# Splitting of the fill matmuls issued around the last row-tile normalisations (four_halved and begin)

A Trainium2 kernel in Tile, reviewed for correctness before it was run.

## The reference

~~~python
import jax, jax.numpy as jnp
from jax import lax
import numpy as np
D_MODEL = 1024
BATCH = 1
SEQ = 512
DEPTH = 1
D_MIX = D_MODEL
D_HGRN = D_MIX // 2
N_HGRN_HEADS = 4
HGRN_HEAD_DIM = D_HGRN // N_HGRN_HEADS
D_CONV = D_MIX - D_HGRN
N_CONV_GROUPS = 8
CONV_WIDTH = 31
D_FF = 2816
CHUNK = 64
ALPHA = (2.0 * DEPTH) ** 0.25
BETA = (8.0 * DEPTH) ** -0.25
LN_EPS = 1e-5
RMS_EPS = 1e-6
D_IN = 4 * D_HGRN + 2 * D_CONV
kernel_name = 'hgrn2_conformer_conv_hybrid_deepnorm'
def layer_norm(x, g, b):
    xf = x.astype(jnp.float32)
    mu = jnp.mean(xf, axis=-1, keepdims=True)
    var = jnp.mean(jnp.square(xf - mu), axis=-1, keepdims=True)
    y = (xf - mu) * lax.rsqrt(var + LN_EPS) * g.astype(jnp.float32) + b.astype(jnp.float32)
    return y.astype(x.dtype)
def swiglu(x, w_gate, w_up, w_down):
    return (jax.nn.silu(x @ w_gate) * (x @ w_up)) @ w_down
def hgrn2_chunkwise(q, k, v, log_f):
    B, T, H, dk = q.shape
    dv = v.shape[-1]
    n = T // CHUNK
    def to_chunks(a):
        a = a.astype(jnp.float32)
        return a.reshape(B, n, CHUNK, H, a.shape[-1]).transpose(1, 0, 3, 2, 4)
    qc, kc, vc, gc = to_chunks(q), to_chunks(k), to_chunks(v), to_chunks(log_f)
    causal = jnp.tril(jnp.ones((CHUNK, CHUNK), dtype=bool))[:, :, None]
    def step(S, inp):
        qi, ki, vi, gi = inp
        b = jnp.cumsum(gi, axis=-2)
        diff = b[..., :, None, :] - b[..., None, :, :]
        decay = jnp.exp(jnp.where(causal, diff, -jnp.inf))
        scores = jnp.einsum('bhtk,bhsk,bhtsk->bhts', qi, ki, decay)
        o_intra = jnp.einsum('bhts,bhsv->bhtv', scores, vi)
        o_inter = jnp.einsum('bhtk,bhkv->bhtv', qi * jnp.exp(b), S)
        b_last = b[..., -1:, :]
        S_new = S * jnp.exp(b_last[..., 0, :])[..., None] + jnp.einsum(
            'bhsk,bhsv->bhkv', ki * jnp.exp(b_last - b), vi)
        return S_new, o_intra + o_inter
    S0 = jnp.zeros((B, H, dk, dv), jnp.float32)
    _, o = lax.scan(step, S0, (qc, kc, vc, gc))
    return o.transpose(1, 0, 3, 2, 4).reshape(B, T, H * dv)
def setup_inputs(seed: int = 0) -> dict:
    key = jax.random.key(seed)
    ks = jax.random.split(key, 24)
    L = DEPTH
    def normal(k, shape, scale):
        return scale * jax.random.normal(k, shape, jnp.float32)
    return {
        'x': normal(ks[0], (BATCH, SEQ, D_MODEL), 1.0),
        'ffn1_w_gate': normal(ks[1], (L, D_MODEL, D_FF), D_MODEL ** -0.5),
        'ffn1_w_up': normal(ks[2], (L, D_MODEL, D_FF), D_MODEL ** -0.5),
        'ffn1_w_down': normal(ks[3], (L, D_FF, D_MODEL), BETA * D_FF ** -0.5),
        'ln1_g': 1.0 + normal(ks[4], (L, D_MODEL), 0.02),
        'ln1_b': normal(ks[5], (L, D_MODEL), 0.02),
        'w_in': normal(ks[6], (L, D_MODEL, D_IN), D_MODEL ** -0.5),
        'lb_logits': normal(ks[7], (L + 1, D_HGRN), 0.1),
        'hgrn_norm_g': 1.0 + normal(ks[8], (L, D_HGRN), 0.02),
        'conv_w': normal(ks[9], (L, CONV_WIDTH, 1, D_CONV), CONV_WIDTH ** -0.5),
        'conv_b': normal(ks[10], (L, D_CONV), 0.02),
        'conv_ln_g': 1.0 + normal(ks[11], (L, D_CONV), 0.02),
        'conv_ln_b': normal(ks[12], (L, D_CONV), 0.02),
        'w_out': normal(ks[13], (L, D_MIX, D_MODEL), BETA * D_MIX ** -0.5),
        'ln2_g': 1.0 + normal(ks[14], (L, D_MODEL), 0.02),
        'ln2_b': normal(ks[15], (L, D_MODEL), 0.02),
        'ffn2_w_gate': normal(ks[16], (L, D_MODEL, D_FF), D_MODEL ** -0.5),
        'ffn2_w_up': normal(ks[17], (L, D_MODEL, D_FF), D_MODEL ** -0.5),
        'ffn2_w_down': normal(ks[18], (L, D_FF, D_MODEL), BETA * D_FF ** -0.5),
        'ln3_g': 1.0 + normal(ks[19], (L, D_MODEL), 0.02),
        'ln3_b': normal(ks[20], (L, D_MODEL), 0.02),
    }
def reference(x, ffn1_w_gate, ffn1_w_up, ffn1_w_down, ln1_g, ln1_b, w_in, lb_logits,
              hgrn_norm_g, conv_w, conv_b, conv_ln_g, conv_ln_b, w_out, ln2_g, ln2_b,
              ffn2_w_gate, ffn2_w_up, ffn2_w_down, ln3_g, ln3_b):
    B, T, _ = x.shape
    lower_bounds = jnp.cumsum(jax.nn.softmax(lb_logits.astype(jnp.float32), axis=0), axis=0)
    for l in range(DEPTH):
        x = layer_norm(ALPHA * x + 0.5 * swiglu(x, ffn1_w_gate[l], ffn1_w_up[l], ffn1_w_down[l]),
                       ln1_g[l], ln1_b[l])
        proj = x @ w_in[l]
        q, f_raw, i_val, g_out, conv_val, conv_gate = jnp.split(
            proj, [D_HGRN, 2 * D_HGRN, 3 * D_HGRN, 4 * D_HGRN, 4 * D_HGRN + D_CONV], axis=-1)
        lb = lower_bounds[l]
        f = lb + (1.0 - lb) * jax.nn.sigmoid(f_raw.astype(jnp.float32))
        k = 1.0 - f
        log_f = jnp.log(f)
        def heads(a):
            return a.reshape(B, T, N_HGRN_HEADS, HGRN_HEAD_DIM)
        o = hgrn2_chunkwise(heads(q), heads(k), heads(i_val), heads(log_f))
        oh = o.reshape(B, T, N_HGRN_HEADS, HGRN_HEAD_DIM)
        oh = oh * lax.rsqrt(jnp.mean(jnp.square(oh), axis=-1, keepdims=True) + RMS_EPS)
        o_a = (oh.reshape(B, T, D_HGRN) * hgrn_norm_g[l].astype(jnp.float32)
               * jax.nn.sigmoid(g_out.astype(jnp.float32))).astype(x.dtype)
        u = conv_val * jax.nn.sigmoid(conv_gate)
        c = lax.conv_general_dilated(
            u, conv_w[l], window_strides=(1,), padding=[(CONV_WIDTH - 1, 0)],
            dimension_numbers=('NWC', 'WIO', 'NWC'), feature_group_count=D_CONV) + conv_b[l]
        o_b = jax.nn.silu(layer_norm(c, conv_ln_g[l], conv_ln_b[l]))
        mix = jnp.concatenate([o_a, o_b], axis=-1) @ w_out[l]
        x = layer_norm(ALPHA * x + mix, ln2_g[l], ln2_b[l])
        x = layer_norm(ALPHA * x + 0.5 * swiglu(x, ffn2_w_gate[l], ffn2_w_up[l], ffn2_w_down[l]),
                       ln3_g[l], ln3_b[l])
    return x
_first_inputs = setup_inputs
def setup_inputs(seed=0):
    import zlib
    import numpy as np
    out = dict(_first_inputs(seed))
    spreads = {}
    factors = {'ln1_g': 2.702,
     'lb_logits': 3.186,
     'hgrn_norm_g': 47.264,
     'conv_b': 6.686,
     'conv_ln_g': 38.674,
     'conv_ln_b': 38.649,
     'ln2_g': 2.838,
     'ln2_b': 2.844,
     'ln3_g': 8.046,
     'ln3_b': 8.36,
     'ln1_b': 4.415}
    for name, (base, spread) in spreads.items():
        noise = np.random.default_rng([zlib.crc32(name.encode()), seed]).standard_normal(out[name].shape)
        drawn = base * np.exp(spread * noise) if base else spread * noise
        out[name] = __import__('jax').numpy.asarray(drawn.astype(out[name].dtype))
    for name, factor in factors.items():
        out[name] = (out[name] * factor).astype(out[name].dtype)
    return out
_narrow_inputs = setup_inputs
def setup_inputs(seed=0):
    out = dict(_narrow_inputs(seed))
    wider = {'hgrn_norm_g': 4.28, 'conv_ln_g': 4.29, 'conv_ln_b': 4.29, 'ln3_g': 3.2, 'ln3_b': 3.19}
    for name, times in wider.items():
        mean = out[name].mean()
        out[name] = (mean + times * (out[name] - mean)).astype(out[name].dtype)
    return out
_drawn_inputs = setup_inputs
def setup_inputs(seed=0):
    import zlib
    import numpy as np
    out = dict(_drawn_inputs(seed))
    spreads = {}
    factors = {}
    for name, (base, spread) in spreads.items():
        noise = np.random.default_rng([zlib.crc32(name.encode()), seed]).standard_normal(out[name].shape)
        drawn = base * np.exp(spread * noise) if base else spread * noise
        out[name] = __import__('jax').numpy.asarray(drawn.astype(out[name].dtype))
    for name, factor in factors.items():
        out[name] = (out[name] * factor).astype(out[name].dtype)
    return out
~~~

## The kernel before

This version passed the check below.

Parts that the change does not touch are left out, as marked.

~~~python
from collections import deque
from itertools import chain
import concourse.bass as bass
import concourse.tile as tile
from concourse import mybir
from concourse._compat import with_exitstack
from concourse.masks import make_identity
F32 = mybir.dt.float32
BF16 = mybir.dt.bfloat16
F32R = mybir.dt.float32r
U8 = mybir.dt.uint8
AF = mybir.ActivationFunctionType
ALU = mybir.AluOpType
PSUM = bass.MemoryType.PSUM
P = 128
T = 512
D = 1024
FF = 2816
NT = T // P
NK = D // P
NF = FF // P
NP = NF // 2
PLAIN = ((0, 0), (0, 1), (1, 0))
H = T // 2
NH = 4
NC = 4
CW = 31
ALPHA = 2.0 ** 0.25
LN_EPS = 1e-5
RMS_EPS = 1e-6
MASKED = (1, 2, 4, 8)
COPIED = (16, 32, 64)
V_LB, V_CB, V_CG, V_CBB, V_CW = 0, 8, 12, 16, 20
V_N = V_CW + NC * CW
PE = mybir.EngineType.PE
SLOTS, AHEAD = 6, 4
PAIR_BANKS, FFN_ACCS = (((0, 2), (1, 3)), ((4, 6), (5, 7))), ((4, 5, 6, 7), (0, 1, 2, 3))
MM3, IDLE = 0.65, (2.6, 1.9)
IDLE_RUNS = 9
NORM_WAITS = (1.3, 6.2)
@with_exitstack
def decoder_layer(ctx, tc, x_tok, x_q, w_first, vec, bcast, ng, w_gu1, w_d1, w_i, w_g, w_col, w_o, w_gu2, w_d2, out):
    nc = tc.nc
    const = ctx.enter_context(tc.tile_pool(name="const", bufs=1))
    act = ctx.enter_context(tc.tile_pool(name="act", bufs=1))
    parts = ctx.enter_context(tc.tile_pool(name="parts", bufs=SLOTS))
    raws = ctx.enter_context(tc.tile_pool(name="raws", bufs=2))
    small = ctx.enter_context(tc.tile_pool(name="small", bufs=4))
    banks = ctx.enter_context(tc.tile_pool(name="banks", bufs=1, space=PSUM))
    def bank(i, *shape):
        return banks.tile([P, *(shape or (512,))], F32, tag=f"bank{i}", name=f"bank{i}")
# ... lines 52 to 62 left out
    def pair_of_parts():
        return (parts.tile([P, 1024], F32R, tag="whi", name="whi"), parts.tile([P, 1024], F32R, tag="wlo", name="wlo"))
    def fetch(src, shape, lo_engine):
        raw = raws.tile([P, 1024], F32, tag="raw", name="raw")
# ... lines 67 to 71 left out
    class Quad:
        def __init__(self, src):
            self.src, self.of = src, {}
            self.raw = raws.tile([P, 4, 512], F32, tag="raw", name="raw")
# ... lines 76 to 87 left out
        def pieces(self):
            raw = self.raw.rearrange("p a (b c) -> p (a b) c", c=2 * P)
            hi, lo = zip(*(pair_of_parts() for _ in range(2)))
            hi, lo = ([t.rearrange("p (a b) -> p a b", a=2) for t in ts] for ts in (hi, lo))
            for names, h, l in zip((("b11", "b12"), ("b21", "b22")), hi, lo):
                self.name(names, h, l)
            def load(half, a, b):
                rows = slice(4 * half + a, 4 * half + b)
                nc.sync.dma_start(out=raw[:, rows, :], in_=self.src[:, rows, :])
            def step(half, a, b):
                r = raw[:, 4 * half + a:4 * half + b, :].rearrange("p k (a m) -> p a k m", a=2)
# ... lines 99 to 104 left out
        def inner(self):
            raw = self.raw
            t13 = raws.tile([P, 2, 512], F32, tag="t13", name="t13", bufs=1)
            nc.vector.tensor_tensor(t13, raw[:, 1:3, :], raw[:, 0:2, :], op=ALU.subtract)
            self.both(("t1", "t3"), t13)
            hi = parts.tile([P, 1, 512], F32R, tag="w2hi", name="w2hi", bufs=2)
            lo = parts.tile([P, 1, 512], F32R, tag="w2lo", name="w2lo", bufs=2)
# ... lines 112 to 133 left out
    def unit():
        ahead(1 + AHEAD)
        return unit_now()
    tok, ch = (2, 512), (NK, P)
    plan_quads(w_gu1, 1)
    plan([w_d1[h, u] for h in range(2) for u in range(NP)], tok, nc.vector)
# ... lines 140 to 147 left out
    plan([w_d2[h, u] for h in range(2) for u in range(NP)], tok, nc.vector)
    def mm3(ps, lh, ll, rh, rl, first, last, **kw):
        nc.tensor.matmul(ps, lhsT=lh, rhs=rh, start=first, stop=False, **kw)
        nc.tensor.matmul(ps, lhsT=lh, rhs=rl, start=False, stop=False, **kw)
        nc.tensor.matmul(ps, lhsT=ll, rhs=rh, start=False, stop=last, **kw)
    def slot(tag, shape, dtype, name):
        return act.tile([P, *shape], dtype, tag=tag, name=name)
    xres = [act.tile([P, D], F32, name=f"xres{i}") for i in range(NT)]
    ident = const.tile([P, P], F32, name="ident")
    negh = const.tile([P, 1], F32, name="negh")
    vecs = const.tile([P, V_N], F32, name="vecs")
    lb = const.tile([P, NH], F32, name="lb")
    oml = const.tile([P, NH], F32, name="oml")
    masks = const.tile([P, len(MASKED), P], U8, name="masks")
    gb = []
    def load_gb(i, t):
        gb[:] = [t[:, 0, :], t[:, 1, :]]
        for j in range(2):
            nc.sync.dma_start(out=t[:, j, :], in_=bcast[2 * i + j:2 * i + j + 1, :].broadcast_to([P, D]))
    def rstd_of(square, eps, n):
        r = small.tile([P, n], F32, tag=f"rstd{n}", name="rstd")
        nc.vector.tensor_scalar(r, square, eps, None, op0=ALU.add)
        nc.gpsimd.tensor_tensor(r, r, negh.broadcast_to([P, n]) if n > 1 else negh, op=ALU.pow)
        return r
    def plain_operand():
        return (slot("xa0", (NK, T), F32R, "xh"), slot("xa1", (NK, T), F32R, "xl"))
    class Halves:
        def __init__(self):
            a = [slot(f"xa{i}", (4, 4, H), F32R, f"a{'hl'[i]}") for i in range(2)]
            b = [slot(f"xb{i}", (3, 4, H), F32R, f"b{'hl'[i]}") for i in range(2)]
            self.parts = a
            self.raw = [slot(t, (4, 2, H), F32, "xr") for t in ("v", "c")]
            at = {"a11": (a, 0), "a12": (a, 1), "a22": (a, 2), "a21": (a, 3), "s4": (a, 3),
                  "s1": (b, 0), "s2": (b, 1), "s3": (b, 2)}
            self.of = {n: (t[0][:, i], t[1][:, i]) for n, (t, i) in at.items()}
        def rows(self, k, kk=slice(None)):
            return [t[:, 1:3, kk] if k else t[:, 0:4:3, kk] for t in self.parts]
        def quarter(self, t, k):
            return self.raw[k][:, :, t]
        def part(self, n, raw):
            split(raw, *self.of[n], nc.vector)
        def sums(self):
            (r11, r12), (r21, r22) = ([self.quarter(t, k) for k in range(2)] for t in range(2))
            nc.vector.tensor_tensor(r22, r21, r22, op=ALU.add)
            nc.vector.tensor_tensor(r21, r11, r21, op=ALU.subtract)
            self.part("s3", r21)
            self.part("s1", r22)
            nc.vector.tensor_tensor(r11, r22, r11, op=ALU.subtract)
            self.part("s2", r11)
            nc.vector.tensor_tensor(r12, r12, r11, op=ALU.subtract)
        def last_sum(self):
            self.part("s4", self.quarter(0, 1))
    operand = []
    def transposed(i, b):
        xh, xl = operand
        for half in range(2):
            ps = bank(b + half, 4, P)
            for j in range(4):
                k = 4 * half + j
                nc.tensor.transpose(ps[:, j, :], xres[i][:, k * P:(k + 1) * P], ident)
            h = xh[:, 4 * half:4 * half + 4, i * P:(i + 1) * P]
            l = xl[:, 4 * half:4 * half + 4, i * P:(i + 1) * P]
            nc.scalar.copy(h, ps)
            nc.vector.tensor_tensor(l, ps, h.bitcast(F32), op=ALU.subtract)
    def transposed_halves(i, b):
        x = operand[0]
        t, sl = i // 2, slice(i % 2 * P, (i % 2 + 1) * P)
        for half in range(2):
            ps = bank(b + half, 4, P)
            for j in range(4):
                k = 4 * half + j
                nc.tensor.transpose(ps[:, j, :], xres[i][:, k * P:(k + 1) * P], ident)
            h, l = (y[:, :, sl] for y in x.of[f"a{t + 1}{half + 1}"])
            nc.scalar.copy(h, ps)
            nc.vector.tensor_tensor(l, ps, h.bitcast(F32), op=ALU.subtract)
            nc.scalar.copy(x.quarter(t, half)[:, :, sl], ps)
        if i == NT - 1:
            x.sums()
    def run(steps):
        for _ in steps:
            pass
    def weave(main, fill):
        owed = 0.0
        for idle in main:
            owed += idle
            while owed > 0.0:
                t = next(fill, None)
                if t is None:
                    owed = 0.0
                    break
                owed -= t
    def rows_out(ks, per, lhs, accs, factor, late, finish, follow=(), before=lambda u: None, then=lambda: None):
        n_units = len(ks) // per
        stats = [small.tile([P, n, 6], F32, tag=f"stats{n}", name="stats") for n in [2] * (NT - 1) + [4]]
        def part(ps, u, hi, lo, i, cols=slice(0, 512), fresh=False):
            for j in range(per):
                n = per * u + j
                h, l = lhs(ks[n])
                mm3(ps, h[:, i * P:(i + 1) * P], l[:, i * P:(i + 1) * P],
                    hi[:, j, cols], lo[:, j, cols], n == 0 or fresh and j == 0, n == len(ks) - 1)
        def add(ps, i, a, b, last=True):
            z = xres[i][:, a:b]
            nc.vector.scalar_tensor_tensor(z, ps, factor, z, op0=ALU.mult, op1=ALU.add)
            n = 256 if i == NT - 1 else 512
            for c in range(a, b, n) if last else ():
                nc.vector.bn_stats(stats[i][:, c // n, :], xres[i][:, c:c + n])
        def norm(i):
            gain, bias = gb
            mv = small.tile([P, 2], F32, tag="mv", name="mv")
            nc.vector.bn_aggr(mv, stats[i])
            r = rstd_of(mv[:, 1:2], LN_EPS / ALPHA ** 2, 1)
            for c in range(2):
                s = slice(c * 512, (c + 1) * 512)
                nc.vector.scalar_tensor_tensor(xres[i][:, s], xres[i][:, s], mv[:, 0:1], gain[:, s],
                                               op0=ALU.subtract, op1=ALU.mult)
            for c in range(2):
                s = slice(c * 512, (c + 1) * 512)
                nc.vector.scalar_tensor_tensor(xres[i][:, s], xres[i][:, s], r, bias[:, s],
                                               op0=ALU.mult, op1=ALU.add)
        acc = [bank(b) for b in accs[0]]
        with tc.manual_schedule(engines={PE}):
            for u in range(n_units):
                before(u)
                hi, lo = unit()
                for i in range(NT):
                    part(acc[i], u, hi, lo, i)
        for i in range(NT):
            add(acc[i], i, 0, 512)
        acc = [bank(b) for b in accs[1]]
        for u in range(n_units - late):
            hi, lo = unit()
            for i in range(NT):
                part(acc[i], u, hi, lo, i)
        then()
        ahead(late)
        kept = [(u, *unit_now()) for u in range(n_units - late, n_units)]
        ahead(SLOTS - late)
        with tc.manual_schedule(engines={PE}):
            left = deque()
            for i in range(NT):
                for n, (u, hi, lo) in enumerate(kept if i < NT - 1 else kept[:-1]):
                    part(acc[i], u, hi, lo, i)
                    if n == 0 and i >= 2 and left:
                        left.popleft()()
                if i < NT - 1:
                    add(acc[i], i, 512, 1024)
                else:
                    part(acc[i][:, 0:256], *kept[-1], i, slice(0, 256))
                    add(acc[i][:, 256:512], i, 768, 1024, False)
                    add(acc[i][:, 0:256], i, 512, 768)
                    ps = bank(accs[1][i - 1], 256)
                    part(ps, *kept[-1], i, slice(256, 512), True)
                    ahead(SLOTS)
                    add(ps, i, 768, 1024)
                norm(i)
                left.append(finish(i))
            follow = iter(follow)
            for wait in NORM_WAITS:
                while wait > 0.0 and (t := next(follow, None)) is not None:
                    wait -= t
                left.popleft()()
            run(follow)
    def four_halved(pp, banks):
        ahead(4)
        us = [unit_now() for _ in range(4)]
        xh, xl = operand
        pp.extend(bank(b) for b in banks)
        for t in range(2):
            sl = slice(256 * t, 256 * (t + 1))
            for ps, (hi, lo) in zip(pp, us):
                for k in range(NK):
                    mm3(ps[:, sl], hi[:, k, :], lo[:, k, :], xh[:, k, sl], xl[:, k, sl], k == 0, k == NK - 1)
                    yield MM3 / 2
        ahead(AHEAD)
    SEVEN = {"p1": ("a11", "b11"), "p2": ("a12", "b21"), "p3": ("s4", "b22"), "p4": ("a22", "t4"),
             "p5": ("s1", "t1"), "p6": ("s2", "t2"), "p7": ("s3", "t3")}
    def product(ps, x, w, n, first=True):
        xn, wn = SEVEN[n]
        (xh, xl), (wh, wl) = x.of[xn], w[wn]
        for k in range(4):
            for j, (l, r) in enumerate(((wh, xh), (wh, xl), (wl, xh))):
                nc.tensor.matmul(ps, lhsT=l[:, k, :], rhs=r[:, k, :], start=first and k == 0 and j == 0,
                                 stop=k == 3 and j == 2, skip_group_check=True)
            yield MM3 / 2
    class Pair:
        def __init__(self, bb, work):
            self.a, self.b = (bank(i, 2, H) for i in bb)
            self.work = work
        def steps(self, x, w, ns):
            a, b, work = self.a, self.b, self.work
            for n in ns:
                ps = {"p1": a[:, 0], "p2": a[:, 0], "p6": a[:, 1],
                      "p7": b[:, 0], "p4": b[:, 0], "p5": b[:, 1], "p3": b[:, 1]}[n]
                yield from product(ps, x, w, n, n in ("p1", "p5", "p6", "p7"))
                if n in ("p1", "p7", "p5"):
                    nc.scalar.copy(work[:, {"p1": 0, "p7": 1, "p5": 2}[n]], ps)
                    if n == "p5":
                        nc.vector.tensor_tensor(work[:, 1], work[:, 1], work[:, 2], op=ALU.add)
                elif n == "p6":
                    nc.vector.tensor_tensor(work[:, 0], a[:, 1], work[:, 0], op=ALU.add)
                    nc.vector.tensor_tensor(work[:, 3], work[:, 0], work[:, 1], op=ALU.add)
        def sums(self):
            u = self.work[:, 0]
            twice = bass.AP(tensor=u.tensor, offset=u.offset, ap=[list(u.ap[0]), [0, 2], [1, H]])
            nc.vector.tensor_tensor(self.work[:, 1:3], self.b, twice, op=ALU.add)
    USUAL, LAST = ("p7", "p1", "p4", "p5", "p2", "p6", "p3"), ("p1", "p7", "p2", "p4", "p5", "p6", "p3")
    def work_tile():
        return small.tile([P, 4, H], F32, tag="work", name="work", bufs=2)
    def tile_parts(w, l, k):
        return (t[:, k % 4, :] for t in w[f"b{k // 4 + 1}{l + 1}"])
    def plain(banks, x, ws):
        for ps, (w, l) in zip(banks, ((w, l) for w in ws for l in range(2))):
            for k in range(NK):
                xh, xl = x.rows(k // 4, k % 4)
                mm3(ps, *tile_parts(w, l, k), xh, xl, k == 0, k == NK - 1)
                yield MM3
    def begin(begun, x, banks):
        ahead(4)
        ws = [unit_now() for _ in range(2)]
        begun.extend(bank(i, 2, H) for i in banks)
        for t in range(2):
            for ps, (w, l) in zip(begun, ((w, l) for w in ws for l in range(2))):
                for k in range(NK):
                    xh, xl = x.of[f"a{t + 1}{k // 4 + 1}"]
                    mm3(ps[:, t], *tile_parts(w, l, k), xh[:, k % 4], xl[:, k % 4], k == 0, k == NK - 1)
                    yield MM3 / 2
        ahead(AHEAD)
    def ffn(x, begun, gb_i, finish, follow=(), then=lambda: None, later=lambda: None):
        with tc.tile_pool(name="ffn", bufs=1) as fp:
            slots = ["h2", "h3", "v", "c", "h4", "h5"]
            hs = []
            def eight(i, shape, dtype, name):
                if slots[i] in ("v", "c"):
                    return slot(slots[i], shape, dtype, name)
                return fp.tile([P, *shape], dtype, tag=slots[i], name=name)
            def h_of(f):
                if f % 2 == 0:
                    hs.append(eight(f // 2, (1 if f == NP - 1 else 2, 4, H), F32, "h"))
                return hs[f // 2][:, f % 2]
            h = []
            def gate_up(s, pr):
                g = h[-1]
                pr.sums()
                if s == 0:
                    nc.scalar.activation(g[:, 0], pr.a[:, 0], AF.Silu)
                    nc.scalar.activation(g[:, 1:4], pr.work[:, 1:4], AF.Silu)
                else:
                    nc.vector.tensor_tensor(g[:, 0], pr.a[:, 0], g[:, 0], op=ALU.mult)
                    nc.vector.tensor_tensor(g[:, 1:4], g[:, 1:4], pr.work[:, 1:4], op=ALU.mult)
            def plain_gate_up(s, banks):
                g = h[-1].rearrange("p (l t) c -> p l t c", l=2)
                for l in range(2):
                    if s == 0:
                        nc.scalar.activation(g[:, l], banks[l], AF.Silu)
                    else:
                        nc.vector.tensor_tensor(g[:, l], banks[l], g[:, l], op=ALU.mult)
            with tc.manual_schedule(engines={PE}):
                h.append(h_of(0))
                for s in range(2):
                    plain_gate_up(s, begun[2 * s:2 * s + 2])
                first = True
                for f in range(1, NP):
                    h.append(h_of(f))
                    for s in range(2):
                        ahead(3)
                        w = unit_now()
                        ahead(3)
                        bb = PAIR_BANKS[f % 2][s]
                        if (f, s) in PLAIN:
                            got = [bank(i, 2, H) for i in bb]
                            run(plain(got, x, [w]))
                            plain_gate_up(s, got)
                            continue
                        pr = Pair(bb, work_tile() if s else h[f])
                        for n in USUAL if f < NP - 1 else LAST:
                            run(pr.steps(x, w, (n,)))
                            if first and n == "p1":
                                x.last_sum()
                                first = False
                        gate_up(s, pr)
            places, hp = {}, {}
            def place(f):
                if f == 0:
                    return (small.tile([P, 1024], F32R, tag="work", name="hh", bufs=2),
                            raws.tile([P, 1024], F32R, tag="t13", name="hl", bufs=1))
                if f <= 4:
                    if f % 2:
                        places[f] = slot(f"xa{f // 2}", (2, 2, 1024), F32R, "hp")
                        t = places[f][:, 0]
                    else:
                        t = places[f - 1][:, 1]
                elif f <= 6:
                    t = slot(f"xb{f - 5}", (2, 1024), F32R, "hp")
                else:
                    t = eight(f - 7, (2, 1024), F32R, "hp")
                return (t[:, 0], t[:, 1])
            def parts_of(f):
                hp[f] = place(f)
                split(h[f].rearrange("p a b -> p (a b)"), *hp[f], nc.vector)
            def before(u):
                if u == 0:
                    parts_of(0)
                if u + 1 < NP:
                    parts_of(u + 1)
                if u == 2:
                    later()
                if u + 1 == NP - 1:
                    load_gb(gb_i, fp.tile([P, 2, D], F32, tag="h4", name="gb"))
            def lhs(n):
                f, l = divmod(n, 2)
                return tuple(y[:, l * T:(l + 1) * T] for y in hp[f])
            rows_out(range(NF), 2, lhs, FFN_ACCS, 0.5 / ALPHA, 4, finish, follow, before, then)
    x1 = Halves()
    with tc.tile_pool(name="first", bufs=1) as fst:
        one = fst.tile([P, 1], F32, name="one")
        nc.vector.memset(one, 0.0)
        nc.scalar.activation(one, one, AF.Exp)
        idle = fst.tile([P, T], BF16, name="idle")
        nc.vector.memset(idle, 0.0)
        ps = bank(7)
        for _ in range(IDLE_RUNS):
            nc.tensor.matmul(ps, lhsT=idle[:, 0:P], rhs=idle, start=True, stop=True)
        pieces = [Quad(w_first[s]) for s in range(2)]
        w0 = [q.of for q in pieces]
        pieces = [q.pieces() for q in pieces]
        for half, a, b in ((0, 0, 1), (0, 1, 2), (0, 2, 3), (0, 3, 4), (1, 0, 2), (1, 2, 4)):
            raw = x1.raw[half][:, a:b]
            nc.sync.dma_start(out=raw, in_=x_q[half, :, a:b])
            for load, _ in pieces:
                load(half, a, b)
            xh, xl = x1.rows(half, slice(a, b))
            split(raw.rearrange("p k t c -> p t k c"), xh, xl, nc.vector)
            for _, step in pieces:
                step(half, a, b)
        begun = [bank(i, 2, H) for i in range(4)]
        for k in range(NK):
            xh, xl = x1.rows(k // 4, k % 4)
            for ps, (w, l) in zip(begun, ((w, l) for w in w0 for l in range(2))):
                mm3(ps, *tile_parts(w, l, k), xh, xl, k == 0, k == NK - 1)
        ahead(2)
        x1.sums()
        ahead(3)
        make_identity(nc, ident)
        nc.gpsimd.memset(negh, -0.5)
        nc.sync.dma_start(out=vecs, in_=vec)
        l0, l1 = vecs[:, V_LB:V_LB + NH], vecs[:, V_LB + NH:V_LB + 2 * NH]
        mx = fst.tile([P, NH], F32, name="mx")
        e = fst.tile([P, 2, NH], F32, name="e")
        nc.vector.tensor_tensor(mx, l0, l1, op=ALU.max)
        nc.vector.tensor_tensor(e[:, 0, :], l0, mx, op=ALU.subtract)
        nc.vector.tensor_tensor(e[:, 1, :], l1, mx, op=ALU.subtract)
        nc.scalar.activation(e, e, AF.Exp)
        nc.vector.tensor_tensor(mx, e[:, 0, :], e[:, 1, :], op=ALU.add)
        nc.vector.reciprocal(mx, mx)
        nc.vector.tensor_tensor(lb, e[:, 0, :], mx, op=ALU.mult)
        nc.vector.tensor_scalar(oml, lb, -1.0, 1.0, op0=ALU.mult, op1=ALU.add)
    def make_masks():
        scratch = small.tile([P, 4, H], F32, tag="work", name="mf", bufs=2).rearrange("p a b -> p (a b)")
        ones, mf = scratch[:, 0:P], scratch[:, P:2 * P]
        nc.gpsimd.memset(ones, 1.0)
        for n, m in enumerate(MASKED):
            nb = P // (2 * m)
            pat = mf.rearrange("p (b h m) -> p b h m", b=nb, h=2)
            nc.gpsimd.affine_select(out=pat, in_=ones.rearrange("p (b h m) -> p b h m", b=nb, h=2),
                                    pattern=[[-2 * m, nb], [0, 2], [0, m]], compare_op=ALU.is_ge,
                                    fill=0.0, base=0, channel_multiplier=1)
            nc.gpsimd.affine_select(out=pat, in_=pat,
                                    pattern=[[2 * m, nb], [0, 2], [0, m]], compare_op=ALU.is_ge,
                                    fill=0.0, base=m - 1, channel_multiplier=-1)
            nc.gpsimd.affine_select(out=pat, in_=pat,
                                    pattern=[[0, nb], [1, 2], [0, m]], compare_op=ALU.is_gt,
                                    fill=0.0, base=0, channel_multiplier=0)
            if n == 0:
                nc.gpsimd.tensor_tensor(mf, mf, ident, op=ALU.add)
            nc.gpsimd.tensor_copy(masks[:, n, :], mf)
    def later():
        make_masks()
        for i in range(NT):
            nc.sync.dma_start(out=xres[i], in_=x_tok[i])
    def after(transpose, b):
        def finish(i):
            return lambda: transpose(i, b)
        return finish
    def lazily(make, *args):
        yield from make(*args)
    conv_first = []
    def next_operand(make):
        operand[:] = make()
    ffn(x1, begun, 0, after(transposed, 4), four_halved(conv_first, (6, 7, 0, 1)),
        lambda: next_operand(plain_operand), later)
    xh, xl = operand
    with tc.tile_pool(name="mix", bufs=1) as mp:
        fq = mp.tile([P, NH, T], F32, name="fq")
        m0, m1 = (slot(f"xb{i}", (3072,), F32, f"m{i}") for i in range(2))
        qk = [m0[:, 0:2048].rearrange("p (a h t) -> p a h t", a=2, h=2), mp.tile([P, 2, 2, T], F32, name="qk1")]
# ... lines 543 to 547 left out
        ngb = parts.tile([P, 512], F32, tag="w2lo", name="ngb", bufs=2)
        diag = [parts.tile([P, NT, P], F32, tag="w2hi", name=f"diag{i}", bufs=2) for i in range(2)]
        totals = raws.tile([P, 2, 512], F32, tag="t13", name="totals", bufs=1)
        ss = mp.tile([P, NH, NT], F32, name="ss")
# ... lines 552 to 556 left out
        def next_bank():
            turn[0] ^= 1
            return bank(6 + turn[0])
        def rows(evac):
            ahead(4)
            us = [unit_now() for _ in range(4)]
            for i in range(NT):
                ps = next_bank()
                for u, (hi, lo) in enumerate(us):
                    for j in range(2):
                        k = 2 * u + j
                        mm3(ps, xh[:, k, i * P:(i + 1) * P], xl[:, k, i * P:(i + 1) * P],
                            hi[:, j, :], lo[:, j, :], k == 0, k == NK - 1)
                        yield MM3
                if i == NT - 1:
                    ahead(AHEAD)
                evac(i, ps)
        def cols(evac):
            hi, lo = unit()
            ps = next_bank()
            for k in range(NK):
                mm3(ps, hi[:, k, :], lo[:, k, :], xh[:, k, :], xl[:, k, :], k == 0, k == NK - 1)
                yield MM3
            evac(ps)
        def value(i, ps):
# ... lines 582 to 585 left out
        def forget_query(h):
            def forget(ps):
                s = small.tile([P, T], F32, tag="work", name="sg", bufs=2)
# ... lines 589 to 592 left out
            def query(ps):
                p2 = ps.rearrange("p (t two) -> p t two", two=2)
                nc.scalar.copy(qk[h // 2][:, 0, h % 2, :].rearrange("p (t two) -> p t two", two=2)[:, :, 0], p2[:, :, 0])
                if h % 2 == 0:
                    odd.append(mp.tile([P, 2, NT, 2, 64], F32, tag="odd", name="odd"))
                nc.scalar.copy(odd[-1][:, h % 2, :, 0, :], p2[:, :, 1].rearrange("p (g t) -> p g t", g=NT))
            return chain(cols(forget), cols(query))
        us, odd = {}, []
        def gate_of(n, pg):
            s = small.tile([P, T], F32, tag="work", name="sg", bufs=2)
            nc.scalar.activation(s, pg, AF.Sigmoid)
            us[n] = mp.tile([P, T + CW - 1], F32, tag=f"u{n}", name="u")
            nc.gpsimd.memset(us[n][:, 0:CW - 1], 0.0)
            return s
        def value_of(n, s, pv):
            nc.vector.tensor_tensor(us[n][:, CW - 1:], pv, s, op=ALU.mult)
        def gated(n):
            got = []
            yield from cols(lambda ps: got.append(gate_of(n, ps)))
            yield from cols(lambda ps: value_of(n, got[0], ps))
        def convolve(ns):
            accs = {n: bank(2 + n % 2) for n in ns}
            for n in ns:
                nc.scalar.activation(accs[n], us[n][:, 0:T], AF.Identity, bias=vecs[:, V_CB + n:V_CB + n + 1],
                                     scale=vecs[:, V_CW + n * CW:V_CW + n * CW + 1])
            for j in range(1, CW):
                for n in ns:
                    w = V_CW + n * CW + j
                    nc.vector.scalar_tensor_tensor(accs[n], us[n][:, j:j + T], vecs[:, w:w + 1], accs[n],
                                                   op0=ALU.mult, op1=ALU.add)
            for n in ns:
                nc.scalar.copy(c[:, n, :], accs[n])
        nbank = {0: (4, 0), 1: (5, 1)}
        def scores(hp):
# ... lines 627 to 636 left out
            def select(h, ps, n, m, k):
                r = slice(0, P - (m if m > 2 else 0))
                mask = masks[:, n:n + 1, :].broadcast_to([P, NT, P])
                nc.vector.copy_predicated(halved(diag[h], m, k)[r], halved(mask, m, k)[r],
                                          ps.rearrange("p g (b m) -> p g b m", m=m)[r])
            yield IDLE[hp]
            both = banks_of()
            for h, ps in enumerate(both):
# ... lines 645 to 663 left out
            nc.vector.tensor_tensor(q4[..., 1], w0[..., 0], t4[..., 0], op=ALU.mult)
            yield IDLE[hp]
            both = banks_of()
            for h, ps in enumerate(both):
# ... lines 668 to 676 left out
            for h, ps in enumerate(both):
                select(h, ps[:, :, 0:64], 0, 1, 1)
                select(h, ps[:, :, 64:128], 1, 2, 1)
            yield IDLE[hp]
            for n, m in enumerate(MASKED[2:] + COPIED + (128, 256), 2):
                both = banks_of()
# ... lines 683 to 709 left out
                for h, ps in enumerate(both):
# ... lines 711 to 718 left out
                    else:
                        nc.scalar.copy(off[h][:, P:5 * P], ps.rearrange("p a b -> p (a b)"))
                yield IDLE[hp]
        def values(hp):
            for h in range(2):
# ... lines 724 to 730 left out
                sq = small.tile([P, NT, P], F32, tag="work", name="sq", bufs=2)
# ... lines 732 to 746 left out
        def conv_norm():
            def forth(i):
# ... lines 749 to 751 left out
                stt = small.tile([P, 6], F32, tag="cst", name="cst")
                nc.vector.bn_stats(stt, ps.rearrange("p a b -> p (a b)"))
                mv = small.tile([P, 2], F32, tag="mv", name="mv")
                nc.vector.bn_aggr(mv, stt)
                r = rstd_of(mv[:, 1:2], LN_EPS, 1)
                cn = small.tile([P, 4, P], F32, tag="work", name="cn", bufs=2)
# ... lines 758 to 764 left out
            c0 = forth(0)
            yield
            c1 = forth(1)
            yield
            back(0, c0)
            yield
            c2 = forth(2)
            back(1, c1)
            yield
            c3 = forth(3)
            yield
            back(2, c2)
            yield
            back(3, c3)
            for n in range(NC):
# ... lines 780 to 787 left out
        with tc.manual_schedule(engines={PE}):
            fill = chain(gated(2), gated(3), rows(value))
            weave(scores(0), fill)
            run(fill)
# ... lines 792 to 796 left out
            ah = mp.tile([P, NH, T], F32R, tag="qk1", name="ah")
            al = [mp.tile([P, T + CW - 1], F32R, tag=f"u{h}", name=f"al{h}")[:, 0:T] for h in range(NH)]
            bh = mp.tile([P, NC, T], F32R, tag="fq", name="bh")
            bl = [parts.tile([P, T], F32R, tag="w2lo", name="bl0", bufs=2)]
            b12 = mp.tile([P, 2, T], F32R, tag="odd", name="bl1")
            bl += [b12[:, 0, :], b12[:, 1, :], mp.tile([P, T], F32R, name="bl3")]
            fill = rows(gate)
            norm = conv_norm()
            def both_norms():
                for n, idle in enumerate(scores(1)):
                    if n >= 3:
                        next(norm, None)
                    yield idle
            weave(both_norms(), fill)
            run(norm)
            values(1)
            run(fill)
        def gates_between(u):
            if u in (1, 2):
                norm_gate(u - 1, ((0, 1), (4, 5))[u - 1])
            elif u == 3:
                load_gb(1, gs.rearrange("p (j i) d -> p j (i d)", j=2))
        begun = []
        rows_out((4, 5, 6, 7, 0, 1, 2, 3), 2,
                 lambda k: (ah[:, k, :], al[k]) if k < NH else (bh[:, k - NH, :], bl[k - NH]),
                 ((2, 3, 6, 7), (0, 1, 4, 5)), 1.0 / ALPHA, 4, after(transposed_halves, 6),
                 lazily(lambda: begin(begun, operand[0], (2, 3, 0, 1))),
                 before=gates_between, then=lambda: next_operand(lambda: [Halves()]))
    def store(i):
# ... lines 826 to 828 left out
        return lambda: None
    ffn(operand[0], begun, 2, store)
def kernel(**inputs):
    import numpy as np
# ... lines 833 to 841 left out
    def down_pairs(w):
        return w.reshape(2, NP, P, 2, 512).transpose(3, 1, 2, 0, 4).reshape(2, NP, P, 1024)
    def rows(w):
        return w.reshape(4, 2, P, 512).transpose(0, 2, 1, 3).reshape(4, P, 1024)
    x = a["x"][0]
    w_in = a["w_in"][0]
    wq, wf, wi, wg, wv, wc = (w_in[:, 512 * i:512 * (i + 1)] for i in range(6))
    both = np.stack([wc.reshape(D, NC, P), wv.reshape(D, NC, P)], 2).reshape(D, D)
    col = np.concatenate([wf, wq, both], 1).reshape(NK, P, 16, P).transpose(2, 1, 0, 3).reshape(16, P, NK * P)
    per = lambda v: v.reshape(-1, P).T
    vec = np.concatenate(
        [per(a["lb_logits"].reshape(-1)), per(a["conv_b"]), per(a["conv_ln_g"]), per(a["conv_ln_b"]),
         a["conv_w"].reshape(CW, NC, P).transpose(2, 1, 0).reshape(P, NC * CW)], 1)
    first = np.stack([a["ffn1_w_gate"][0], a["ffn1_w_up"][0]]).reshape(2, NK, P, 2, NP, P)[:, :, :, :, 0]
    first = first.transpose(0, 2, 1, 3, 4).reshape(2, P, NK, 2 * P)
    arrays = {
        "x_tok": x.reshape(NT, P, D),
# ... lines 859 to 864 left out
        "w_d1": down_pairs(a["ffn1_w_down"][0]),
        "w_i": rows(wi),
        "w_g": rows(wg),
        "w_col": col,
        "w_o": down(a["w_out"][0], NC),
# ... lines 870 to 874 left out
    args = [nc.dram_tensor(n, v.shape, mybir.dt.from_np(v.dtype), kind="ExternalInput").ap() for n, v in arrays.items()]
    res = nc.dram_tensor("out", (T, D), F32, kind="ExternalOutput").ap()
# ... lines 877 to 881 left out
~~~

## The change

While the last two row tiles are normalised and transposed, the PE fills its idle time with the first products of the next stage, taken in halves of 256 tokens. The change keeps the halves for three of the four banks only. The fourth bank is computed once at the full 512 columns after the halves, so its stationary operands are loaded once instead of twice. Both fill generators, `four_halved` and `begin`, get the same treatment.

~~~diff
--- before.py
+++ after.py
@@ -313,12 +313,15 @@
         xh, xl = operand
         pp.extend(bank(b) for b in banks)
         for t in range(2):
             sl = slice(256 * t, 256 * (t + 1))
-            for ps, (hi, lo) in zip(pp, us):
+            for ps, (hi, lo) in zip(pp[:3], us):
                 for k in range(NK):
                     mm3(ps[:, sl], hi[:, k, :], lo[:, k, :], xh[:, k, sl], xl[:, k, sl], k == 0, k == NK - 1)
                     yield MM3 / 2
+        for k in range(NK):
+            mm3(pp[3], *(w[:, k, :] for w in us[3]), xh[:, k, :], xl[:, k, :], k == 0, k == NK - 1)
+            yield MM3
         ahead(AHEAD)
     SEVEN = {"p1": ("a11", "b11"), "p2": ("a12", "b21"), "p3": ("s4", "b22"), "p4": ("a22", "t4"),
              "p5": ("s1", "t1"), "p6": ("s2", "t2"), "p7": ("s3", "t3")}
     def product(ps, x, w, n, first=True):
@@ -365,13 +368,16 @@
         ahead(4)
         ws = [unit_now() for _ in range(2)]
         begun.extend(bank(i, 2, H) for i in banks)
         for t in range(2):
-            for ps, (w, l) in zip(begun, ((w, l) for w in ws for l in range(2))):
+            for ps, (w, l) in zip(begun[:3], ((w, l) for w in ws for l in range(2))):
                 for k in range(NK):
                     xh, xl = x.of[f"a{t + 1}{k // 4 + 1}"]
                     mm3(ps[:, t], *tile_parts(w, l, k), xh[:, k % 4], xl[:, k % 4], k == 0, k == NK - 1)
                     yield MM3 / 2
+        for k in range(NK):
+            mm3(begun[3], *tile_parts(ws[1], 1, k), *x.rows(k // 4, k % 4), k == 0, k == NK - 1)
+            yield MM3
         ahead(AHEAD)
     def ffn(x, begun, gb_i, finish, follow=(), then=lambda: None, later=lambda: None):
         with tc.tile_pool(name="ffn", bufs=1) as fp:
             slots = ["h2", "h3", "v", "c", "h4", "h5"]
~~~

## The check

The check is the build for the chip, then a run in the instruction-level simulator with its race detector on. The run must end, and the outputs must be finite and agree with the reference within bounds. The ways it can end:

A. it passes
B. a data race: two accesses to the same memory (SBUF, PSUM or DRAM) that nothing orders, a PSUM bank conflict among them
C. a semaphore race: a wait that different increments can meet, or an increment or clear that is not ordered with a wait and can change what the wait sees
D. deadlock or hang: instructions wait on each other for ever, whether the build finds the cycle, the simulator stops, or the run times out
E. NaN or inf turns up in an output or on the way
F. wrong values: finite, but they differ from the reference by more than the check allows
G. a read of memory that was never written or still holds another tile's data, or an access out of bounds
H. the build refuses the kernel: no space, an operand or instruction that the hardware rules do not allow, or a check of the builder such as low-precision accumulation
I. the chip stops the program with an error

## The review, before the run

**Order of the fill against the writes of the operand (riskiest).** The half `t == 1` reads tokens 256–511. These come from row tiles 2 and 3, written by `finish(2)` and `finish(3)`. Nothing but emission order protects that read. A matmul emitted before the copies of `transposed(3, 4)` gets no dependency on them; the later copies merely wait for the matmul.

In `rows_out`, `left.popleft()()` runs `finish(0)` at i = 2 and `finish(1)` at i = 3. Two finishes remain. The loop over `NORM_WAITS = (1.3, 6.2)` spends 1.3 of fill, runs `finish(2)`, spends 6.2, then runs `finish(3)`. Each `next(follow)` emits one `mm3` and yields `MM3 / 2`, which is 0.325.

The safe budget is the number of `t == 0` steps. Before the change it was 4 × 8 = 32. With `pp[:3]` it is 3 × 8 = 24.

- Wait 6.2: after 19 steps 0.025 is left, so it takes 20 steps.
- Wait 1.3: on paper this is exactly 4 steps, giving 24 in all and no slack. In doubles it is not exact.
  - Let 0.65 = M·2^-53 with M = 5854679515581645, which is odd. In units of 2^-54, 1.3 is 4M and 0.325 is M.
  - The first subtraction gives 3M, an odd value where the spacing is 2 units. The tie rounds to 3M+1.
  - The second gives 2M+1, another tie, which rounds to 2M+2.
  - The third gives M+2 exactly, and the fourth leaves 2 units, about 1.1e-16.
  - `while wait > 0.0` is still true, so a fifth step is taken.

The total before `finish(3)` is therefore 25. The 25th step is `t == 1`, bank 0, k = 0, with `xh[:, 0, 256:512]` and `xl[:, 0, 256:512]`. `finish(2)` has written columns 256–383. Columns 384–511 are written only by `finish(3)`, emitted afterwards. `tc.manual_schedule(engines={PE})` keeps the PE in exactly this order.

`xh` and `xl` are new tiles from `plain_operand()` in slots `xa0` and `xa1`, last held by the `hp` parts from `place(f)`. The unwritten columns are bytes of that earlier tile, and the simulator refuses such a read. Were it let through, stale finite numbers would enter the projection for the last 128 tokens.

**begin.** The counting is the same: 24 safe steps, 25 taken. The extra one reads `x.of["a21"]` at k = 0 before `transposed_halves(3, 6)` writes its columns 128–255. This is a second instance, later in the run.

**The new full-width products.** They come after all six half groups, at step 49 and later. Those steps are emitted by `run(follow)`, after `finish(3)`, so their operands are complete.

**Shapes.** `x.rows(0, k)` gives indices 0 and 3 (a11, a21), and `x.rows(1, k)` gives 1 and 2 (a12, a22), each [P, 2, H]. This matches `begun[3]` and the use in `plain`. `tile_parts(ws[1], 1, k)` is the fourth (w, l) pair. `us[3]` unpacks as hi, lo in the order `mm3` takes. All safe.

**PSUM.** Fill banks 6, 7, 0, 1 do not meet transpose banks 4, 5, nor the extra accumulator in bank 2. In the mix stage the fill uses 2, 3, 0, 1 and the transposes use 6, 7. The full-width group starts at k = 0 and stops at k = 7 over a whole bank. The two half groups in the other banks run one after the other on disjoint columns, as before. Safe.

**Weight slots and semaphores.** `ahead(4)`, the `unit_now()` calls and the closing `ahead(AHEAD)` are in the same places, so unit order and counts are unchanged. Tile derives all waits. No new cycle is visible: the copies of `finish(3)` wait for a matmul that waits for nothing later.

**Numerics.** The same three-term products are summed in the same k order. Safe apart from the early read.

Least trust: the `NORM_WAITS` loop against the shortened `for ps, (hi, lo) in zip(pp[:3], us)`.

A 0.06, B 0.02, C 0.01, D 0.02, E 0.03, F 0.07, G 0.78, H 0.01, I 0.00

Forecast: G

## The result

The version read memory that it had not written, or went out of bounds.

~~~text
RuntimeError: Attempt to read data for sbuf tensor xh_3257 (id: 329) accessed memory that's potentially conflicting with
  - hp_2643 (line 154, id: 262)
~~~

## The repair

A later version passed the same check. Against the failing version:

~~~diff
--- before.py
+++ after.py
@@ -31,19 +31,19 @@
 MASKED = (1, 2, 4, 8)
 COPIED = (16, 32, 64)
 V_LB, V_CB, V_CG, V_CBB, V_CW = 0, 8, 12, 16, 20
 V_N = V_CW + NC * CW
 PE = mybir.EngineType.PE
 SLOTS, AHEAD = 6, 4
 PAIR_BANKS, FFN_ACCS = (((0, 2), (1, 3)), ((4, 6), (5, 7))), ((4, 5, 6, 7), (0, 1, 2, 3))
 MM3, IDLE = 0.65, (2.6, 1.9)
 IDLE_RUNS = 9
-NORM_WAITS = (1.3, 6.2)
+NORM_WAITS = (1.2, 6.2)
 @with_exitstack
 def decoder_layer(ctx, tc, x_tok, x_q, w_first, vec, bcast, ng, w_gu1, w_d1, w_i, w_g, w_col, w_o, w_gu2, w_d2, out):
     nc = tc.nc
     const = ctx.enter_context(tc.tile_pool(name="const", bufs=1))
     act = ctx.enter_context(tc.tile_pool(name="act", bufs=1))
     parts = ctx.enter_context(tc.tile_pool(name="parts", bufs=SLOTS))
     raws = ctx.enter_context(tc.tile_pool(name="raws", bufs=2))
     small = ctx.enter_context(tc.tile_pool(name="small", bufs=4))
     banks = ctx.enter_context(tc.tile_pool(name="banks", bufs=1, space=PSUM))
~~~

## Why

**The fault.** `rows_out` does not check that the operand is complete before it emits fill. It takes steps from `follow` by a time budget: `while wait > 0.0 and (t := next(follow, None)) is not None:`, then `left.popleft()()`. At that point `finish(2)` and `finish(3)` are still owed. Each call of `next` emits one `mm3` and yields `MM3 / 2` = 0.325.

The half `t == 1` reads `xh[:, k, 256:512]`. `finish(2)` writes columns 256–383 of that range and `finish(3)` writes columns 384–511. Only steps of the half `t == 0` may therefore be emitted before `finish(3)`. Before the change there were 4 × 8 = 32 such steps. With `zip(pp[:3], us)` there are 3 × 8 = 24.

**The count.** `NORM_WAITS = (1.3, 6.2)` takes 25 steps.

- The wait of 6.2 takes 20 steps, because 19 × 0.325 = 6.175 leaves 0.025.
- The wait of 1.3 would take 4 steps in exact arithmetic. In doubles, four subtractions of 0.325 leave about 1.1e-16, and `wait > 0.0` is still true. A fifth step is taken.

The old code also took 25 steps, inside its 32, so it passed. In the new code step 25 is the first one of `t == 1`: `pp[0]`, k = 0. Its first matmul reads `xh[:, 0, 256:512]` before the transposes and copies of `finish(3)` have been emitted. `tc.manual_schedule(engines={PE})` keeps the PE in that order. The matmul can have no dependency on a write that comes later in the code.

**The message.** `xh` is made by `slot("xa0", (NK, T), F32R, "xh")`. The first FFN's `place` earlier put an `hp` tile in the same slot, for f = 1 and 2: `places[f] = slot(f"xa{f // 2}", (2, 2, 1024), F32R, "hp")`. Columns 384–511 of `xh` had not been written, so those bytes still belonged to `hp`. Line 154, which the message gives for `hp`, is the `act.tile` call inside `slot`, by the printed line counts. The name `xh` rules out `begin`, which reads a `Halves` object; the other matmuls that read `xh`, in the mix stage, are emitted after `finish(3)`, which leaves `four_halved`.

**The repair.** It changes one constant: `NORM_WAITS = (1.2, 6.2)`. Three steps leave 0.225 of the 1.2, and the fourth ends the wait, well away from a rounding edge. The total is 4 + 20 = 24, so every step before `finish(3)` belongs to `t == 0`. Step 25 is emitted by `run(follow)` after `finish(3)`, and Tile then orders it after the copies.

This is a cure: the early read is gone, and the checker is not bypassed. The same constant covers `begin`, which has the same 24 safe steps and would have read `x.of["a21"]` too early. The failing run stopped before reaching that point (not run).

The repair uses all 24 safe steps and leaves no margin. The new full-width loops over `pp[3]` and `begun[3]` have nothing to do with the fault: they start at step 49, and the repair leaves them as they are.

**Not settled.** The message does not name the matmul that read. That it is step 25 rests on the count above, which the repair agrees with: removing one step was enough to pass.

## On a chip

It would do harm on a chip. By the code, the PE stream holds the matmul ahead of the transposes of row tile 3, and the Trainium skill's page "TensorE: Matmul & The Clock Gate" says matmuls start and complete in program order. The matmul would always multiply leftover `hp` numbers into columns 384–511 of the first fill bank, giving finite wrong values for the last 128 tokens and no error (not run).

## The review in hindsight

The review was right, and the deciding step was counting the fill against the shrunken budget: "The total before `finish(3)` is therefore 25", set against 24 safe steps. The paper value of 1.3 / 0.325 is exactly 4, which would have given 24 and a pass. Carrying the subtraction through in doubles, down to "the fourth leaves 2 units, about 1.1e-16", turned a borderline case into a definite fault.

It also named the slot's previous holder, the `hp` parts from `place(f)`, which the tool message confirms. From that it chose G over wrong values, on the ground that the simulator refuses such a read.

There is one small flaw of wording. It calls the place of the early step "`t == 1`, bank 0", meaning `pp[0]`. That is PSUM bank 6, while bank 0 is `pp[2]`. The argument does not depend on it.

## What to carry to other kernels

When work is interleaved by a time budget and not by a dependency, count the steps the budget lets through and compare them with the steps whose inputs have already been written in code order. Redo that count whenever the order or size of the work items changes, even if the budget line is untouched. If a budget is an exact multiple of the step cost, work the subtraction out in floating point, because a tiny positive remainder buys one more step.
